# A change to a kernel

A Trainium2 kernel in raw Bass. Each change is traced through the code before it is run; then its result is given, and at the end why.

## The inputs

From the reference program:

~~~python
D_MODEL = 1024
BATCH = 1
SEQ = 2048
DEPTH = 1
DEC_BATCH = 8
DEC_SEQ = 16
PAST_LEN = 1024
CHUNK = 64
N_BAND = 8
A_WIN = N_BAND * CHUNK
D_MIX = D_MODEL
GROUP_W = D_MIX // 4
H_A = 4
DH_A = GROUP_W // H_A
REL_CLIP = 128
H_B = 4
DH_B = GROUP_W // H_B
H_C = 4
P_C = GROUP_W // H_C
G_C = 2
N_C = 128
CONV_C = 4
XBC_W = GROUP_W + 2 * G_C * N_C
G_D = 4
DG_D = GROUP_W // G_D
SPAT = 128
D_FF = ((8 * D_MODEL // 3 + 127) // 128) * 128
CONV_F = 3
IN_SIZES = (GROUP_W, GROUP_W, GROUP_W, GROUP_W, GROUP_W, GROUP_W, GROUP_W, H_B, H_B, GROUP_W, XBC_W, H_C, GROUP_W, GROUP_W)
W_IN_COLS = sum(IN_SIZES)
EPS = 1e-6
NEG = -1e30
kernel_name = 'hybrid_chunk_streaming_encoder_step'
~~~

The reference program's inputs, by name, type and shape:

~~~text
x_prompt: float32 [1, 2048, 1024]
x_sample: float32 [8, 16, 1024]
c_prompt: float32 [1, 1024]
c_sample: float32 [8, 1024]
cache_a_k: float32 [1, 8, 512, 4, 64]
cache_a_v: float32 [1, 8, 512, 4, 64]
state_b_c: float32 [1, 8, 4, 64, 64]
state_b_n: float32 [1, 8, 4, 64]
state_b_m: float32 [1, 8, 4]
state_c_ssm: float32 [1, 8, 4, 64, 128]
state_c_conv: float32 [1, 8, 3, 768]
state_ffn_conv: float32 [1, 8, 2, 2816]
w_ada: float32 [1, 1024, 6144]
b_ada: float32 [1, 6144]
g_norm_mix: float32 [1, 1024]
g_norm_ffn: float32 [1, 1024]
w_in: float32 [1, 1024, 3340]
w_out: float32 [1, 1024, 1024]
a_rel_bias: float32 [1, 4, 257]
b_i_bias: float32 [1, 4]
b_f_bias: float32 [1, 4]
b_norm_g: float32 [1, 256]
c_conv_w: float32 [1, 4, 768]
c_conv_b: float32 [1, 768]
c_dt_bias: float32 [1, 4]
c_a_log: float32 [1, 4]
c_d_skip: float32 [1, 4]
c_norm_g: float32 [1, 256]
d_norm_g: float32 [1, 256]
d_w_s: float32 [1, 4, 128, 128]
d_b_s: float32 [1, 4, 128]
f_w_gate: float32 [1, 1024, 2816]
f_w_up: float32 [1, 1024, 2816]
f_conv_w: float32 [1, 3, 2816]
f_conv_b: float32 [1, 2816]
f_w_down: float32 [1, 2816, 1024]
g_final: float32 [1024]
~~~

## The kernel

This version passes the check below. Parts that the changes do not touch are left out, as marked.

~~~python
from contextlib import ExitStack
import concourse.bass as bass
from concourse import mybir
F32 = mybir.dt.float32
F32R = mybir.dt.float32r
ALU = mybir.AluOpType
ACT = mybir.ActivationFunctionType
AX = mybir.AxisListType.X
P = 128
D = 1024
KD = D // P
SEQ = 2048
NT = SEQ // P
NB, TS = 8, 16
GW = 256
H, DH = 4, 64
NSTATE = 128
XW = 768
# ... lines 19 to 24 left out
EPS = 1e-6
# ... lines 26 to 35 left out
        self.engine, self.sem, self.base, self.count, self.per_tile = engine, sem, 0, 0, None
# ... lines 37 to 53 left out
        self.engine = engine
# ... lines 55 to 71 left out
def make_constants(nc, sb, sem):
    c = {
        "ident": sb("ident", [P, P]),
        "ones": sb("ones", [P, P]),
# ... lines 76 to 85 left out
    def program(pool):
# ... lines 87 to 92 left out
        g.memset(c["eps"][:], EPS).then_inc(made, 1)
# ... lines 94 to 115 left out
def rel_bias_rows(nc, sem, A, S, rev, ext):
# ... lines 117 to 119 left out
    def extend(dve):
        dve.wait_ge(s_in, 16)
        nc.vector.tensor_scalar(ext[:, 0:512], rev[:, 0:1].to_broadcast([H, 512]), -1.0, None, ALU.mult).then_inc(s_e, 1)
# ... lines 123 to 141 left out
TOK_W, CHAN_W = sum(w for _, w in TOK_PIECES), 2 * XW
# ... lines 143 to 145 left out
class TokenWeights:
    def __init__(self, A, sem, raw, w_hi, w_lo):
        self.raw = raw
        self.w_hi, self.w_lo = w_hi, w_lo
# ... lines 150 to 153 left out
        at = 0
# ... lines 155 to 157 left out
    def high(self, nc, act, k):
        act.wait_ge(self.s_in[k], 16 * len(TOK_PIECES))
        nc.scalar.activation(self.w_hi[:, k, 0:TOK_W], self.raw[:, k, 0:TOK_W], ACT.Copy).then_inc(self.s_hi, 1)
    def low(self, nc, dve, k):
        dve.wait_ge(self.s_hi, k + 1)
        nc.vector.tensor_tensor(self.w_lo[:, k, 0:TOK_W], self.raw[:, k, 0:TOK_W],
                                self.w_hi[:, k, 0:TOK_W], ALU.subtract).then_inc(self.s_lo, 1)
def projections(nc, sem, A, O, S, c, keep, par, w_hi, w_lo, cd, w_tok, rel_spread, rel_stored, s_first):
# ... lines 166 to 177 left out
    with ExitStack() as ctx:
# ... lines 179 to 197 left out
        w_raw = [raw[:, j * XW:(j + 1) * XW].rearrange("p (n c) -> p n c", c=P) for j in range(3)]
# ... lines 199 to 211 left out
        G = H * NT
        gr = raw[0:G, 912:912 + 10 * P].rearrange("p (r t) -> p r t", r=10)
# ... lines 214 to 221 left out
        gates, gates_s, dt, col, dec = (par[n] for n in ("gates", "gates_s", "dt", "col", "dec"))
# ... lines 223 to 260 left out
        def _(sp):
# ... lines 262 to 275 left out
            def load_w(m):
# ... lines 277 to 281 left out
                for first, w in CHAN_PIECES[half]:
                    src = w_view[k][:, first:first + w].rearrange("p (n c) -> p n c", c=P)
                    sp.dma_start(w_raw[m % NRAW][:, at:at + w // P, :], src).then_inc(s_wraw[m % NRAW], 16)
# ... lines 285 to 352 left out
            for g in range(NGR):
# ... lines 354 to 372 left out
                if g == 2:
                    sp.wait_ge(s_gd, GATE_ROWS_DONE)
                    sp.wait_ge(s_ga, GATE_EXP_DONE)
                    for r, row in enumerate((R_NMX, R_CS, R_E + 3, R_E)):
                        for h in range(H):
                            sp.dma_start(S["bc"][:, r, h, :], gr[h * NT:(h + 1) * NT, row, :]).then_inc(s_gst, 16)
# ... lines 379 to 389 left out
        def _(act):
# ... lines 391 to 428 left out
            def w_high(m):
# ... lines 430 to 435 left out
                a.activation(w_hi[:, k, half * XW:(half + 1) * XW].rearrange("p (n c) -> p n c", c=P), w_raw[m % NRAW], ACT.Copy).then_inc(s_whi, 1)
# ... lines 437 to 515 left out
            for g in range(NGR):
                for u in range(CU):
# ... lines 518 to 536 left out
                    if g == 2 and u == 3:
                        act.wait_ge(s_gd, GATE_ROWS_DONE)
                        a.activation(gr[:, R_E:R_E + 5, :], gr[:, R_E:R_E + 5, :], ACT.Exp).then_inc(s_ga, 1)
# ... lines 540 to 565 left out
        def _(dve):
# ... lines 567 to 621 left out
            def w_low(m):
# ... lines 623 to 667 left out
            def late_columns(q):
                dve.wait_ge(s_lcol, q + 1)
                ks = slice(q % 2 * 4, q % 2 * 4 + 4)
                cols = aux[:, 0:4 * NS].rearrange("p (k s) -> p k s", k=4)
                if q < 2:
                    v.tensor_copy(keep["ffn_shift"][:, ks, :], cols).then_inc(s_lkeep, 1)
# ... lines 674 to 695 left out
            def gate_scans():
# ... lines 697 to 700 left out
                v.tensor_tensor_scan(gr[:, R_NB, :], one, ap[:, 1, :], 0.0, ALU.mult, ALU.add).then_inc(s_gd, 1)
                v.tensor_tensor_scan(gr[:, R_CS, :], one, ap[:, 2, :], 0.0, ALU.mult, ALU.add).then_inc(s_gd, 1)
                dve.wait_ge(s_gd, 7)
                v.tensor_tensor(gr[:, R_A, :], ap[:, 0, :], gr[:, R_NB, :], ALU.add).then_inc(s_gd, 1)
                dve.wait_ge(s_gd, 8)
                v.tensor_tensor_scan(gr[:, R_MX, :], gr[:, R_A, :], gr[:, R_A, :], NEG, ALU.max, ALU.max).then_inc(s_gd, 1)
# ... lines 707 to 717 left out
            def gate_args():
# ... lines 719 to 721 left out
                v.tensor_scalar(gr[:, R_MX, :], gr[:, R_MX, :], m0[:, 0:1], None, ALU.max).then_inc(s_gd, 1)
                dve.wait_ge(s_gd, 14)
                v.tensor_scalar(gr[:, R_E, :], gr[:, R_MX, :], m0[:, 0:1], -1.0, ALU.subtract, ALU.mult)
                v.tensor_tensor(gr[:, R_E + 1, :], gr[:, R_NB, :], gr[:, R_MX, :], ALU.subtract)
                v.tensor_scalar(gr[:, R_E + 2, :], gr[:, R_A, :], gr[:, R_MX, P - 1:P], None, ALU.subtract)
                v.tensor_copy(gr[:, R_E + 3, :], gr[:, R_CS, :])
                v.tensor_scalar(gr[:, R_E + 4, :], gr[:, R_CS, :], gr[:, R_CS, P - 1:P], -1.0, ALU.subtract, ALU.mult
                                ).then_inc(s_gd, 1)
                v.tensor_scalar(gr[:, R_NMX, :], gr[:, R_MX, :], -1.0, None, ALU.mult).then_inc(s_gd, 1)
                dve.wait_ge(s_gd, 16)
                v.tensor_scalar(gr[:, R_NB, :], gr[:, R_CS, :], -1.0, None, ALU.mult).then_inc(s_gd, 1)
            def gate_decays():
                dve.wait_ge(s_ga, GATE_EXP_DONE)
                v.tensor_scalar(diag[:, 0, :], c["ident"][0:G, 0:G], gr[:, R_E, P - 1:P], None, ALU.mult).then_inc(s_gd, 1)
                v.tensor_scalar(diag[:, 1, :], c["ident"][0:G, 0:G], gr[:, R_E + 3, P - 1:P], None, ALU.mult).then_inc(s_gd, 1)
            def gate_keep():
                dve.wait_ge(s_gp, 4)
                v.tensor_copy(col[:], aux[:, 0:5 * G].rearrange("p (r g) -> p r g", r=5)).then_inc(s_gd, 1)
                v.tensor_copy(dec[:], f_ps[:, 256:256 + 2 * G].rearrange("p (r g) -> p r g", r=2)).then_inc(s_gd, 1)
                dve.wait_ge(s_gd, GATE_ROWS_DONE + 4)
                v.tensor_tensor(col[:, C_WC, :], col[:, C_WC, :], dt[:].rearrange("p h i -> p (h i)"), ALU.mult).then_inc(s_gd, 1)
                dve.wait_ge(s_gd, GATE_ROWS_DONE + 5)
            v.tensor_copy(repeat.rearrange("k (b t) -> k b t", b=NB), spread(c["ident"][0:TS, 0:TS], 1, NB)).then_inc(s_set, 1)
# ... lines 745 to 755 left out
            for n in range(NTT):
# ... lines 757 to 769 left out
                if n == LASTN:
                    for k in range(KD):
                        chan_low(0, k)
                    for m in range(2 * KD):
                        w_low(m)
# ... lines 775 to 818 left out
        def _(pe):
# ... lines 820 to 827 left out
            def product(dst, n, k, u):
                at, w = UNITS[u]
                j = n % 2
                for a, b in ((th_hi, w_hi), (th_hi, w_lo), (th_lo, w_hi)):
                    last = t.matmul(dst, a[j][:, k, :], b[:, k, at:at + w], start=(k == 0 and a is th_hi and b is w_hi),
# ... lines 833 to 884 left out
            def set_up():
# ... lines 886 to 892 left out
            def project_first():
                pe.wait_ge(s_lo, 1)
                for k in range(KD):
# ... lines 896 to 900 left out
                    if k == 1:
                        set_up()
# ... lines 903 to 918 left out
            def chan_unit(g, u):
# ... lines 920 to 925 left out
                cols = slice(u * P, (u + 1) * P)
                for k in range(KD):
# ... lines 928 to 935 left out
                    t.matmul(dst, w_hi[:, k, cols], hi, start=(k == 0), stop=False)
                    t.matmul(dst, w_hi[:, k, cols], lo, start=False, stop=False)
                    last = t.matmul(dst, w_lo[:, k, cols], hi, start=False, stop=(k == KD - 1))
# ... lines 939 to 958 left out
            for g in range(NGR):
                for u in range(CU):
# ... lines 961 to 985 left out
                    if g == 1 and u == 11:
                        pe.wait_ge(s_gd, 9)
                        for r, row in enumerate((R_MX, R_NB)):
                            last = t.transpose(f_ps[0:1, r * G:(r + 1) * G], gr[:, row, P - 1:P], c["ident"][0:G, 0:G])
# ... lines 990 to 994 left out
                    if g == 2 and u == 8:
                        pe.wait_ge(s_ga, GATE_EXP_DONE)
                        pe.wait_ge(s_gd, GATE_ROWS_DONE + 2)
                        for r, row in enumerate((R_E + 1, R_E + 2, R_E + 4, R_A, R_NB)):
                            t.transpose(aux[:, r * G:(r + 1) * G], gr[:, row, :], c["ident"][0:G, 0:G])
                        for r in range(2):
                            last = t.matmul(f_ps[:, 256 + r * G:256 + (r + 1) * G], c["ones"][0:G, :], diag[:, r, :], start=True,
# ... lines 1002 to 1014 left out
C_FLOOR, C_WB, C_WC, C_A, C_NCS = range(5)
# ... lines 1016 to 1037 left out
def modulation(nc, sem, A, S, c, const_program, keep, par, cd, w_in):
    with ExitStack() as ctx:
        _, ps = new_pools(nc, ctx)
        JS = (4, 5, 0, 1, 2, 3)
        NG, GROUPS = len(JS), COL_GROUPS
# ... lines 1043 to 1113 left out
        def _(dve):
# ... lines 1115 to 1124 left out
            nc.vector.tensor_copy(to_who[0][:], fold[:, 0:1].to_broadcast([P, P])).then_inc(s_fold, 1)
# ... lines 1126 to 1201 left out
ROWS = 8
R_INTER, R_FLOOR, R_WB, R_CS, R_WC, R_A, R_NCS, R_DT = range(ROWS)
def sample_stage(nc, sem, A, O, S, c, par, w_raw, k_turned, w_hi, w_lo, p_stored, s_first, m_first):
    NG = NB // 2
    SB = HIST + TS
    with ExitStack() as ctx:
        sb, ps = new_pools(nc, ctx, "s_")
        W1 = DH + 1
        k_in = w_raw[:].rearrange("p b (n d) -> p b n d", n=NPAST)
# ... lines 1211 to 1223 left out
        row_par, m0, gc, skip = par["row"], par["m0"], par["gc"], par["skip"]
        cst = sb("cst", [P, 2, NB, W1])
        n_out, hst = sb("n_out", [NB, GW]), sb("hst", [P, NG, H, P])
# ... lines 1227 to 1231 left out
        col = sb("col", [P, ROWS, H])
        dec, dec_c, dec_h = sb("dec", [P, 2 * H, P]), sb("dec_c", [P, 2, NB]), sb("dec_h", [P, NG, H])
# ... lines 1234 to 1243 left out
        yz, ssc, rsc_m, rsc = sb("yz", [P, GW]), sb("ssc", [P, 1]), sb("rsc_m", [P, 1]), sb("rsc", [P, 1])
        y = sb("y", [P, 2 * GW])
        m = ps("m", [P, 8, 512])
        B_T, B_S, B_Q, B_E, B_X, B_B = 0, 2, 4, 5, 6, 7
# ... lines 1248 to 1254 stand in the diff
            cb_done cb_kept qk_done ssm_turned ssm_kept qc_done qct_kept qc_turned qc_kept yi_done yit_kept yi_turned yi_kept
            dec_args dec_exp weights nums_done ys_done v1_made v1w_made xd_made xsk_made xwl_made vws_done vws_used
            yb_var rstd_b yz_done sq_c rstd_c ready dve act pool stored decays_kept c_scaled h_scaled c_ps h_ps c_added
            h_added m_done n_turned n_kept n_back n_out""".split()
        E = {n: sem("s_" + n) for n in names}
        s_k, s_v = [sem(f"s_k_loaded{b}") for b in range(NB)], [sem(f"s_v_loaded{j}") for j in range(NG)]
        block = ctx.enter_context(nc.Block())
        def half(h):
            return slice(h % 2 * DH, h % 2 * DH + DH)
        @block.sync
        def _(sp):
# ... lines 1266 to 1270 left out
            sp.dma_start(tok[:], S["tok"][SEQ:SEQ + P, :]).then_inc(E["mix_in"], 16)
            sp.dma_start(xc[:], S["xc"][:, :, SEQ:SEQ + P]).then_inc(E["mix_in"], 16)
            sp.dma_start(qt[:], S["qb"][:, :, SEQ:SEQ + P]).then_inc(E["mix_in"], 16)
            sp.dma_start(qa[:], S["qa"][:, :, SEQ:SEQ + P]).then_inc(E["att_in"], 16)
            sp.dma_start(k_new[:], S["ka"][:, :, SEQ:SEQ + P]).then_inc(E["att_in"], 16)
            sp.dma_start(v_new[:], S["v"][SEQ:SEQ + P, :].rearrange("(b t) n -> t b n", b=NB)).then_inc(E["att_in"], 16)
# ... lines 1277 to 1279 left out
            for h in range(H):
                sp.dma_start(cst[half(h), h // 2, :, 0:DH], A["state_b_c"][0, :, h].rearrange("b d e -> d b e")
                             ).then_inc(E["cst_loaded"], 16)
# ... lines 1283 to 1288 left out
            for k in range(KD):
                sp.dma_start(w_raw[:, k, :], w_view[k]).then_inc(E["w_loaded"], 16)
# ... lines 1291 to 1295 left out
            def store_ya(j):
                sp.wait_ge(E["ya_done"], j + 1)
                for b2 in range(2):
                    rows = slice((2 * j + b2) * TS, (2 * j + b2 + 1) * TS)
# ... lines 1300 to 1304 left out
            for h in range(H):
                sp.dma_start(O["s_b_c"][0, :, h].rearrange("b d e -> d b e"), cst[half(h), h // 2, :, 0:DH]
# ... lines 1307 to 1317 left out
        def _(pe):
# ... lines 1319 to 1351 left out
            def attend(j):
# ... lines 1353 to 1355 left out
                for n in range(NPAST + 1):
                    for b2 in range(2):
                        b, rows = 2 * j + b2, slice(b2 * DH, (b2 + 1) * DH)
# ... lines 1359 to 1363 left out
            def turn_ssm():
                pe.wait_ge(s_first.s_ssm, 16 * NB)
                pe.wait_ge(E["n_kept"], 2)
                for g in range(NG):
                    if g == 1:
                        pe.wait_ge(E["xs_kept"], 1)
                    elif g >= 2:
                        pe.wait_ge(E["ssm_kept"], g - 1)
                    for h in range(H):
                        last = t.transpose(m[:, (B_B, B_X)[g % 2], h * P:(h + 1) * P], ssm[:, g, h, :], ident[:])
                    last.then_inc(E["ssm_turned"], 1)
            def old_c():
                pe.wait_ge(E["cst_loaded"], 16 * H)
                pe.wait_ge(E["n_kept"], 2)
                pe.wait_ge(E["ssm_kept"], NG)
                for h in range(H):
                    for b in range(NB):
                        at = h // 2 * P + b * TS
                        last = t.matmul(m[0:W1, (B_X, B_B)[h % 2], at:at + TS], cst[half(h), h // 2, b, :],
                                        qt[half(h), h // 2, b * TS:(b + 1) * TS], start=True, stop=True)
                last.then_inc(E["qc_done"], 1)
            def old_h():
                pe.wait_ge(E["ssm_kept"], NG)
                pe.wait_ge(E["kb_kept"], 1)
                pe.wait_ge(E["cb_kept"], 1)
                for b in range(NB):
                    for h in range(H):
                        at = h // 2 * P + b * TS
                        last = t.matmul(m[half(h), B_E, at:at + TS], hst[:, b // 2, h, b % 2 * DH:(b % 2 + 1) * DH],
# ... lines 1393 to 1438 left out
            pe.wait_ge(E["mix_in"], 48)
# ... lines 1440 to 1497 left out
            for a in range(2):
                last = t.transpose(m[0:NB, B_Q, a * P:(a + 1) * P], cst[:, a, :, DH], ident[:])
# ... lines 1500 to 1502 left out
        def _(act):
# ... lines 1504 to 1536 left out
            for g in range(NG):
                act.wait_ge(E["ssm_turned"], g + 1)
                a.activation(hst[:, g], m[:, (B_B, B_X)[g % 2], :].rearrange("p (h n) -> p h n", h=H), ACT.Copy
                             ).then_inc(E["ssm_kept"], 1)
# ... lines 1541 to 1558 left out
            a.activation(dec[:], dec[:], ACT.Exp).then_inc(E["dec_exp"], 1)
# ... lines 1560 to 1571 left out
            act.wait_ge(E["w_loaded"], 16 * KD)
            act.wait_ge(E["scores"], NG)
            for k in range(KD - 1, KD - 3, -1):
                a.activation(w_hi[:, k, :], w_raw[:, k, :], ACT.Copy).then_inc(E["w_high"], 1)
            keep_probs(3)
            for k in range(KD - 3, -1, -1):
                a.activation(w_hi[:, k, :], w_raw[:, k, :], ACT.Copy).then_inc(E["w_high"], 1)
# ... lines 1579 to 1581 left out
        def _(pool):
# ... lines 1583 to 1586 left out
            pool.wait_ge(E["mix_in"], 48)
            p_stored(pool)
            step(g.memset(v1[:, :, DH:W1], 1.0))
            step(g.tensor_tensor(v1[:, :, 0:DH], tok[:, T_VB:T_VB + GW].rearrange(heads, h=H),
                                 c["ones"][:, 0:1].unsqueeze(2).to_broadcast([P, H, DH]), ALU.mult))
# ... lines 1592 to 1595 left out
            g.tensor_tensor(xsk[:], xsv, spread(skip[:], 2, DH), ALU.mult).then_inc(E["xsk_made"], 1)
            pool.wait_ge(E["cols_kept"], 1)
            g.tensor_tensor(xdt[:], xsv, spread(col[:, R_DT, :], 2, DH), ALU.mult).then_inc(E["xd_made"], 1)
            g.tensor_tensor(v1w[:], v1[:], spread(col[:, R_WB, :], 2, W1), ALU.mult).then_inc(E["v1w_made"], 1)
            g.tensor_tensor(xwl[:], xsv, spread(col[:, R_WC, :], 2, DH), ALU.mult).then_inc(E["xwl_made"], 1)
# ... lines 1601 to 1610 left out
            def scale_c(n):
                g.tensor_tensor(cst[:, n], cst[:, n], spread(dec_c[:, n, :], 2, W1), ALU.mult).then_inc(E["c_scaled"], 1)
# ... lines 1613 to 1624 left out
            pool.wait_ge(E["ssm_turned"], NG)
# ... lines 1626 to 1641 left out
        def _(dve):
# ... lines 1643 to 1664 left out
            def add_c(n):
# ... lines 1666 to 1669 left out
                to = cst[:, a, 4 * q:4 * q + 4, :]
# ... lines 1671 to 1690 left out
            for lo, hi in segments:
                ins = v.tensor_tensor_scan(nb[:, lo:hi], c["ones"][0:H, lo:hi], soft[:, 0, lo:hi], 0.0, ALU.mult, ALU.add)
            step(ins)
            step.settle()
            for lo, hi in segments:
                ins = v.tensor_tensor_scan(arg[:, 3, lo:hi], c["ones"][0:H, lo:hi], u_in[:, 0, lo:hi], 0.0, ALU.mult, ALU.add)
# ... lines 1697 to 1709 left out
            step(v.tensor_tensor(streams(arg[:, 4, :]), spread(arg[:, 3, TS - 1:P:TS], 2, TS), streams(arg[:, 3, :]),
                                 ALU.subtract))
            step.settle()
            step(v.tensor_tensor(m0[:], mx[:, TS - 1:P:TS], nb[:, TS - 1:P:TS], ALU.subtract))
            step.settle()
# ... lines 1715 to 1720 stand in the diff
                for r in range(2):
                    part = slice(r * DH, (r + 1) * DH)
                    v.tensor_copy(q_blk[part, :, pair, r, :], qa[part, pair, :].rearrange("p (b t) -> p b t", b=NB)
                                  ).then_inc(E["q_blocks"], 1)
            dve.wait_ge(E["n_turned"], 1)
            for r in range(2):
                v.tensor_copy(cst[half(r), :, :, DH], m[half(r), B_B, 0:NB * H].rearrange("p (b a r) -> p r a b", b=NB, r=2)[:, r]
# ... lines 1728 to 1743 left out
            v.tensor_copy(col[:], m[:, B_E, 0:ROWS * H].rearrange("p (r h) -> p r h", r=ROWS)).then_inc(E["cols_kept"], 1)
            ends_ps = m[:, B_E, 32:32 + 2 * NB * H].rearrange("p (h n b) -> p h n b", h=H, n=2)
            for r in range(2):
                part = slice(r * DH, (r + 1) * DH)
                v.tensor_copy(dec_c[part], ends_ps[part, r:H:2, 0, :]).then_inc(E["decays_kept"], 1)
            for r in range(2):
                part = slice(r * DH, (r + 1) * DH)
                v.tensor_copy(dec_h[part], ends_ps[part, :, 1, r:NB:2].rearrange("p h g -> p g h")).then_inc(E["decays_kept"], 1)
            dve.wait_ge(E["cols_kept"], 1)
            for n, r in enumerate((R_A, R_NCS)):
                for h in range(H):
                    at = h % 2 * 256 + n * P
                    ins = v.tensor_scalar(dec[:, n * H + h, :], m[:, B_X + h // 2, at:at + P], col[:, r, h:h + 1], 0.0,
# ... lines 1757 to 1760 left out
            step(v.tensor_tensor(nums[:], qc[:], spread(col[:, R_INTER, :], 2, W1), ALU.mult))
            yz3 = yz[:].rearrange(heads, h=H)
            dve.wait_ge(E["yi_kept"], 1)
            step(v.tensor_tensor(yz3, yi[:].rearrange(heads, h=H), spread(col[:, R_CS, :], 2, DH), ALU.mult))
            dve.wait_ge(E["dec_exp"], 1)
            dve.wait_ge(E["qk_done"], 2)
            step(v.tensor_tensor(dec[:], dec[:], spread(c["tri_s"][:], 1, 2 * H), ALU.mult))
            step.settle()
            v.tensor_tensor(wt[:], m[:, B_Q, :].rearrange("p (h t) -> p h t", h=H), dec[:, 0:H, :], ALU.mult).then_inc(E["weights"], 1)
            dve.wait_ge(E["cb_kept"], 1)
            for grp in range(2):
                ins = v.tensor_tensor(gt[:, 2 * grp:2 * grp + 2, :], spread(cbs[:, grp, :], 1, 2),
                                      dec[:, H + 2 * grp:H + 2 * grp + 2, :], ALU.mult)
# ... lines 1774 to 1782 left out
            step(v.tensor_tensor(den[:], den[:], col[:, R_FLOOR, :], ALU.max))
# ... lines 1784 to 1799 left out
            v.tensor_scalar(var[:], d2[:], 1.0 / DH, EPS, ALU.mult, ALU.add).then_inc(E["yb_var"], 1)
# ... lines 1801 to 1825 left out
            for k in range(KD - 1, 3, -1):
                dve.wait_ge(E["w_high"], KD - k)
                v.tensor_tensor(w_lo[:, k, :], w_raw[:, k, :], w_hi[:, k, :], ALU.subtract).then_inc(E["w_low"], 1)
def mixers(nc, sem, A, O, S, c, keep, par, w_raw, w_hi, w_lo, m_first, ffn_first):
# ... lines 1830 to 1833 left out
    with ExitStack() as ctx:
        sb, ps = new_pools(nc, ctx, "m_")
        sb("first_space", [P, m_first.words])
        gc, skip_col = par["gc"], par["skip_col"]
# ... lines 1838 to 1842 left out
        skip = sb("skip", [P, 2, P])
# ... lines 1844 to 1858 left out
        hst = sb("hst", [P, H, DH])
        dec_c = sb("dec_c", [P, 2, NT])
        gate, prod = sb("gate", [P, D]), sb("prod", [P, D])
        xr, h2 = [sb(f"xr{j}", [P, D]) for j in range(2)], sb("h2", [P, KD, P])
        wt, cst = sb("wt", [P, H, P]), sb("cst", [P, 2, W1])
        m = ps("m_ps", [P, 8, 512])
        flat = m[:].rearrange("p b n -> p (b n)")
        B_P, B_PV, B_O, B_G, B_H = 3, 4, 5, 6, 7
        names = """scores odd_tail odd_scores xs_turned y_turned kb_turned cb_done qk_done out_done probs_turned pv_done nums_done ys_done states_ps
# ... lines 1868 to 1874 stand in the diff
            (m_first.s_q, "q"), (m_first.s_tok, "tok"), (m_first.s_xc, "xc"), (m_first.s_bc, "bc")))
        s_v, s_x = ([sem(f"m_{n}_loaded{j}") for j in range(2)] for n in ("v", "x"))
        s_x2 = [sem(f"m_x2_stored{j}") for j in range(2)]
        def blocks(i):
            return min(i + 1, NPAST + 1)
# ... lines 1880 to 1891 left out
        def _(sp):
            def cols(i):
                return slice(i * P, (i + 1) * P)
# ... lines 1895 to 1929 left out
            def store_x(mm):
                rows = slice(SEQ, SEQ + P) if mm == 0 else cols(mm - 1)
                sp.wait_ge(E["x2_done"], 2 * mm + 2)
                sp.dma_start(S["x2"][rows, :], xr[mm % 2][:]).then_inc(s_x2[mm % 2], 16)
            def store_h2(mm):
                rows = slice(SEQ, SEQ + P) if mm == 0 else cols(mm - 1)
# ... lines 1936 to 1949 left out
            def store_states():
                for h in range(H):
                    part, a = slice(h % 2 * DH, h % 2 * DH + DH), h // 2
                    sp.dma_start(O["p_b_c"][0, 0, h], cst[part, a, 0:DH]).then_inc(E["finals"], 16)
                    sp.dma_start(O["p_b_n"][0, 0, h:h + 1].rearrange("h d -> d h"), cst[part, a, DH:W1],
                                 allow_slow_non_contiguous=True).then_inc(E["finals"], 16)
                sp.wait_ge(E["ssm_kept"], 1)
# ... lines 1957 to 1968 left out
            for n in range(NM + 1):
# ... lines 1970 to 1974 left out
                if n == 0:
                    sp.wait_ge(E["out_read"], 2)
                    sp.dma_start(gate[:], S["mix_gate"][:, 0, :]).then_inc(E["gate_loaded"], 16)
# ... lines 1978 to 1999 left out
        def _(pe):
            t = nc.tensor
            ident = c["ident"][:]
            def half(h):
                return slice(h % 2 * DH, h % 2 * DH + DH)
# ... lines 2005 to 2013 left out
            def scores(i, a):
                nk = blocks(i)
                first = (i - nk + 1) * P
                j, even, odd = i % 2, slice(0, DH), slice(DH, P)
# ... lines 2018 to 2089 left out
            def out_part(mm, hf, ks):
                for q in ks:
# ... lines 2092 to 2096 left out
                    elif hf == 0 and q == 4:
                        pe.wait_ge(E["w_out_low"], 4)
# ... lines 2099 to 2101 left out
                    cs = slice(hf * 512, hf * 512 + 512)
                    t.matmul(m[:, B_O, :], yt_hi[:, k, :], w_hi[:, k, cs], start=(q == 0), stop=False)
                    t.matmul(m[:, B_O, :], yt_hi[:, k, :], w_lo[:, k, cs], start=False, stop=False)
                    last = t.matmul(m[:, B_O, :], yt_lo[:, k, :], w_hi[:, k, cs], start=False, stop=(q == KD - 1))
                    if hf and q == 5:
                        last.then_inc(E["ya_used"], 1)
                if ks[-1] == KD - 1:
# ... lines 2109 to 2133 left out
            def turn_h2(mm, half_):
# ... lines 2135 to 2141 left out
                    pe.wait_ge(E["weights"], mm + 2)
                else:
                    pe.wait_ge(E["h2_half"], 2 * mm)
                for k in range(4):
                    last = t.transpose(m[:, (B_G, B_H)[half_], k * P:(k + 1) * P], prod[:, (4 * half_ + k) * P:(4 * half_ + k + 1) * P],
# ... lines 2147 to 2152 stand in the diff
                pe.wait_ge(E["max_done"], H * (i + 1))
                for a in range(2):
                    for r in range(2):
                        t.matmul(m[:, r, a * W1:(a + 1) * W1], wt[:, 2 * a + r, :], v1[:, 2 * a + r, :], start=True, stop=False)
                    for r in range(2):
                        part = slice(r * DH, r * DH + DH)
                        last = t.matmul(m[:, r, a * W1:(a + 1) * W1], qs[part, a, :], cst[part, a, :], start=False, stop=True)
# ... lines 2160 to 2165 stand in the diff
                for g in range(2):
                    at = g * P
                    t.matmul(m[:, 2, at:at + P], xc[j][:, g, :], skip[:, g, :], start=True, stop=False)
                    for r in range(2):
                        h = 2 * g + r
                        sl = slice(at + r * DH, at + (r + 1) * DH)
                        t.matmul(m[:, 2, sl], bc[j][:, 8 + h, :], hst[:, h, :], start=False, stop=False)
# ... lines 2173 to 2183 left out
                    last = t.matmul(m[:, 0, 256 + g * P:256 + (g + 1) * P], xs_b[:, GW + g * P:GW + (g + 1) * P],
                                    xwl[:, 2 * g:2 * g + 2, :].rearrange("p h d -> p (h d)"), start=True, stop=True)
                last.then_inc(E["states_ps"], 1)
            def turn_states():
                pe.wait_ge(E["states_done"], NT)
# ... lines 2189 to 2196 stand in the diff
                if on:
                    turn_xs(i)
                    scores(i, 0)
                    turn_kb(i)
                if o is not None:
# ... lines 2202 to 2243 left out
        def _(act):
# ... lines 2245 to 2281 left out
            act.dma_start(gate[:], S["mix_gate"][:, 1, :]).then_inc(E["gate_loaded"], 16)
# ... lines 2283 to 2331 left out
        def _(pool):
# ... lines 2333 to 2341 left out
            def prepare_rows(i):
# ... lines 2343 to 2346 left out
                for gr in range(2):
                    ins = g.tensor_tensor(bc[j][:, 8 + 2 * gr:10 + 2 * gr, :], bc[j][:, 8 + 2 * gr:10 + 2 * gr, :],
                                          spread(xc[j][:, 4 + gr, :], 1, 2), ALU.mult)
                ins.then_inc(E["decayed_c"], 1)
            def prepare_values(i):
# ... lines 2352 to 2357 left out
                g.tensor_tensor(v1[:, :, 0:DH], tok[j][:, T_VB:T_VB + GW].rearrange(heads, h=H),
                                c["ones"][:, 0:1].unsqueeze(2).to_broadcast([P, H, DH]), ALU.mult).then_inc(E["v1_made"], 1)
                g.tensor_tensor(qs[:], qb[j][:], inter[j][:], ALU.mult).then_inc(E["q_scaled"], 1)
                pool.wait_ge(E["v1_made"], i + 1)
                g.tensor_tensor(v1w[:], v1[:], spread(col_of(C_WB, i), 2, W1), ALU.mult).then_inc(E["v1w_made"], 1)
            def col_of(r, i):
                return par["col"][:, r, :].rearrange("p (h i) -> p h i", h=H)[:, :, i]
            g.memset(v1[:, :, DH:W1], 1.0).then_inc(E["setup_pool"], 1)
            pool.wait_ge(E["setup_pool"], 1)
# ... lines 2367 to 2372 stand in the diff
                    pool.wait_ge(E["sq2"], q + 1)
                    rstd(rs2[:], rs2_m[:], ss2[:], H + 1, "rstd_2")
                if i is None:
                    continue
                pool.wait_ge(E["xs_kept"], i + 1)
# ... lines 2378 to 2391 left out
        def _(dve):
# ... lines 2393 to 2396 left out
            def add_columns(i):
                dve.wait_ge(E["masked"], i + 1)
                cols = par["col"][:, C_A:C_NCS + 1, :].rearrange("p n (h i) -> p n h i", h=H)[:, :, :, i]
# ... lines 2400 to 2412 left out
            def yt_low(mm, hf):
                dve.wait_ge(E["yt_hi"], 2 * mm + hf + 1)
                k0 = 4 if hf == 0 else 2 if mm else 0
                at, ks = k0 % 4 * P, slice(k0, 4 * (2 - hf))
                v.tensor_tensor(yt_lo[:, ks, :], m[:, (B_P, B_G)[hf], at:512].rearrange("p (k t) -> p k t", t=P), yt_hi[:, ks, :],
# ... lines 2418 to 2441 left out
            def gated(mm, hf):
                dve.wait_ge(E["out_done"], 2 * mm + hf + 1)
                if hf == 0:
                    dve.wait_ge(E["gate_loaded"], 16 if mm == 0 else 32)
# ... lines 2446 to 2448 left out
                cs = slice(hf * 512, hf * 512 + 512)
# ... lines 2450 to 2452 left out
            def sample_half(hf):
                ks = slice(hf * 4, hf * 4 + 4)
                dve.wait_ge(E["h2_turned"], hf + 1)
                to = h2[:, ks, :].rearrange("p k (b t) -> p k b t", b=NB)
                step(v.tensor_tensor(to, m[:, (B_G, B_H)[hf], :].rearrange("p (k b t) -> p k b t", k=4, b=NB),
                                     spread(keep["ffn_scale"][:, ks, 1:], 3, TS), ALU.mult))
                step.settle()
                v.tensor_tensor(to, to, spread(keep["ffn_shift"][:, ks, 1:], 3, TS), ALU.add).then_inc(E["h2_half"], 1)
            def normalise_b(i):
                floor = pairs(par["col"][:, C_FLOOR, :].rearrange("p (h i) -> p h i", h=H)[:, :, i])
# ... lines 2463 to 2476 left out
                step(v.scalar_tensor_tensor(d2[:], den[:], EPS, den[:], ALU.mult, ALU.mult))
# ... lines 2478 to 2495 left out
                out = y[i % 2][:, GW:2 * GW].rearrange("p (a r d) -> p r a d", a=2, r=2)
                ob = tok[i % 2][:, T_OB:T_OB + GW].rearrange("p (a r d) -> p r a d", a=2, r=2)
                v.tensor_tensor(out, hb[:].rearrange("p (r a) d -> p r a d", r=2), ob, ALU.mult).then_inc(E["yb_done"], 1)
            def finish_c(i):
                dve.wait_ge(E["rstd_c"], i + 1)
# ... lines 2501 to 2506 stand in the diff
                                           ALU.mult, ALU.add)
                for h in range(H):
                    ins = v.scalar_tensor_tensor(hst[:, h, :], hst[:, h, :], par["dec"][:, 1, h * NT + i:h * NT + i + 1],
# ... lines 2510 to 2533 stand in the diff
                if on:
                    largest(i, 0)
                    largest(i, 1)
                    make_gt(i)
# ... lines 2538 to 2546 left out
                if o == NT:
                    dve.wait_ge(E["ssm_turned"], 1)
                    v.tensor_copy(wt[0:DH], m[0:DH, 0, :].rearrange("p (h n) -> p h n", h=H)).then_inc(E["ssm_kept"], 1)
# ... lines 2550 to 2576 left out
class SampleFirst:
    def __init__(self, nc, ctx, sem, A, S):
        self.A, self.S, self.rel_stored = A, S, None
# ... lines 2580 to 2585 left out
    def load(self, sp, part):
        if part < NB:
            half_ = slice(part % 2 * DH, part % 2 * DH + DH)
            sp.dma_start(self.ssm[half_, part // 2], self.A["state_c_ssm"][0, part].rearrange("h p n -> p h n")
                         ).then_inc(self.s_ssm, 16)
        elif part < NB + 2:
            r = part - NB
            sp.dma_start(self.n_rows[:, r * DH:(r + 1) * DH], self.A["state_b_n"][0].rearrange("b h d -> (b h) d")
                         ).then_inc(self.s_n, 16)
        else:
            b2 = part - NB - 2
            if b2 == 0:
                self.rel_stored(sp)
            sp.dma_start(self.bias_in[b2 * DH:(b2 + 1) * DH, :], rel_tile(self.S, slice(0, TS), slice(0, HIST + TS)).rearrange(
                "t h j -> h t j")).then_inc(self.s_bias, 16)
class MixerFirst:
# ... lines 2602 to 2611 left out
    def wide(self, act, S):
        act.dma_start(self.band[:], rel_tile(S, slice(0, P), slice(0, BAND))).then_inc(self.s_band, 16)
# ... lines 2614 to 2626 left out
def feed_forward_tiles(nc, ctx):
# ... lines 2628 to 2632 left out
    for name in ("w_hi", "w_lo"):
# ... lines 2634 to 2652 left out
    tile("part", [P, 4, HALF])
# ... lines 2654 to 2685 left out
class FirstLoads:
    def __init__(self, nc, A, S, F, c, sem):
        self.nc, self.A, self.S, self.F, self.c = nc, A, S, F, c
# ... lines 2689 to 2704 left out
        for n, (k, at) in enumerate(((0, 0), (0, HALF), (4, 0), (4, HALF))):
# ... lines 2706 to 2711 left out
        t, ident = self.nc.tensor, self.c["ident"]
# ... lines 2713 to 2731 left out
    def sums_and_low(self, dve, bank):
# ... lines 2733 to 2743 left out
        v.tensor_tensor(F["w_lo"][:, 0:2 * BLK], F["raw_g"][0][:], F["w_hi"][:, 0:2 * BLK], ALU.subtract).then_inc(self.w1_lo, 1)
# ... lines 2745 to 2749 left out
    def high_w1_b21(self, act):
        act.wait_ge(self.raw_g[0], 16)
        self.nc.scalar.activation(self.F["w_hi"][:, 0:2 * BLK], self.F["raw_g"][0][:], ACT.Copy).then_inc(self.w1_hi, 1)
# ... lines 2753 to 2759 left out
def feed_forward(nc, sem, A, O, S, c, F, ffn_first, m_stored):
    with ExitStack() as ctx:
# ... lines 2762 to 2767 left out
        h_hi, h_lo, w_hi, w_lo, raw_g, raw_u, sums, part, mid, mid_raw = (
            F[n] for n in ("h_hi", "h_lo", "w_hi", "w_lo", "raw_g", "raw_u", "sum", "part", "mid", "mid_raw"))
# ... lines 2770 to 2775 left out
        d_hi, d_lo = ([w[:, j * D:(j + 1) * D] for j in range(2)] for w in (w_hi, w_lo))
        m_hi, m_lo = ([w[:, (4 + j) * BLK:(4 + j) * BLK + HALF] for j in range(2)] for w in (w_hi, w_lo))
# ... lines 2778 to 2808 left out
        s_lhi, s_llo, s_lmhi, s_lmlo, s_lused = (sem("last_" + n) for n in ("w_hi", "w_lo", "mid_hi", "mid_lo", "used"))
# ... lines 2810 to 2847 left out
        def group(w, g):
            return w[:, {1: slice(0, 2 * BLK), 2: slice(2 * BLK, 4 * BLK), 3: slice(4 * BLK, 6 * BLK), 4: slice(6 * BLK, 7 * BLK)}[g]]
# ... lines 2850 to 2860 left out
        def _(sp):
# ... lines 2862 to 2879 left out
            def store_sums(f):
                for g in (2, 3):
                    sp.wait_ge(s_lo[g], f + 1)
                    for n, w in enumerate((w_hi, w_lo)):
                        sp.dma_start(sums_at(f, 2 * n + g - 2), group(w, g).bitcast(F32)).then_inc(s_sst[g - 2], 16)
            def load_sums(s, f):
                n = f + s * KF
                for g, free in ((2, P5), (3, P3)):
# ... lines 2888 to 2893 left out
                    for m, w in enumerate((w_hi, w_lo)):
# ... lines 2895 to 3248 left out
        def _(act):
            a_ = nc.scalar
            def high(s, q, j, g, opening=False):
# ... lines 3252 to 3263 left out
                a_.activation(group(w_hi, g), raw_group(s, q, g, j), ACT.Copy).then_inc(s_hi[g], 1)
            def copy_tap(f):
                a_.activation(tap[:], at_f(taps, f), ACT.Copy).then_inc(s_tap, 1)
            def keep_p1(s, n, j):
# ... lines 3268 to 3271 left out
                a_.activation(part[:, 0, 0:w], bank[j][0][:, 0:w], ACT.Copy).then_inc(s_p1, 1)
            def unit(s, q, j):
# ... lines 3274 to 3288 left out
                a_.activation(part[:, 1, 0:w], A_[:, 0:w], ACT.Copy).then_inc(s_u2, 1)
# ... lines 3290 to 3294 left out
                a_.activation(part[:, 2, 0:w], C_[:, 0:w], ACT.Copy).then_inc(s_p5, 1)
# ... lines 3296 to 3351 left out
            def pair_high(s, k, part_):
# ... lines 3353 to 3361 left out
                else:
                    act.wait_ge(s_tadd, k * 4 + (16 * s + 4))
                    a_.activation(at_k(3, 7), part[:, :, 0:h], ACT.Copy).then_inc(s_thi, 1)
# ... lines 3365 to 3459 left out
        def _(dve):
            v = nc.vector
            own = Steps(dve, s_dve)
            def low(s, q, j, g):
# ... lines 3464 to 3467 left out
                v.tensor_tensor(group(w_lo, g), raw_group(s, q, g, j), group(w_hi, g), ALU.subtract).then_inc(s_lo[g], 1)
# ... lines 3469 to 3482 left out
            def sum_22(n, w, a_bank):
# ... lines 3484 to 3487 left out
                v.tensor_tensor(part[:, 3, 0:w], a_bank[:, 0:w], part[:, 2, 0:w], ALU.add).then_inc(s_c22, 1)
            def unit(s, q, j):
# ... lines 3490 to 3499 left out
                v.tensor_tensor(g_buf[:, 2:2 + w], D_[:, 0:w], part[:, 0, 0:w], ALU.add).then_inc(s_c11, 1)
# ... lines 3501 to 3526 left out
                v.tensor_tensor(g_buf[:, 2 + w:2 + prompt], C_[:, 0:here], part[:, 1, 0:here], ALU.add).then_inc(s_c12, 1)
# ... lines 3528 to 3555 left out
                v.tensor_tensor(mid[j][:, w:2 * w], part[:, 3, 0:w], gate_on[:, w:2 * w], ALU.mult).then_inc(s_mid, 1)
# ... lines 3557 to 3571 left out
            def pair_step(s, k, part_):
# ... lines 3573 to 3593 left out
                else:
                    dve.wait_ge(s_thi, k * 2 + (8 * s + 2))
                    v.tensor_tensor(at_k(h_lo, 3, 7), part[:, :, 0:h], at_k(h_hi, 3, 7), ALU.subtract).then_inc(s_tlo, 1)
# ... lines 3597 to 3656 left out
            def finish_halves():
                dve.wait_ge(s_lss, 1)
                v.tensor_scalar(mean[:, 0:1], ss[:, 2:3], 1.0 / D, EPS, ALU.mult, ALU.add).then_inc(s_lmean, 1)
# ... lines 3660 to 3752 left out
    par = {name: sb("par_" + name, shape) for name, shape in {
        "gd": [P, GW], "gb": [P, GW], "gate_bias": [P, 3 * H], "na": [P, H], "taps": [P, 5, KX],
        "row": [H, 6], "m0": [H, NB], "gc": [P, GW], "skip": [P, H], "skip_col": [P, 2],
        "gates": [P, 3 * H, NT], "gates_s": [P, 3 * H], "dt": [P, H, NT], "col": [P, 5, H * NT], "dec": [P, 2, H * NT]}.items()}
# ... lines 3757 to 3773 left out
def kernel_body(nc, A, O):
    with ExitStack() as ctx:
# ... lines 3776 to 3778 left out
        S = {name: nc.dram_tensor("scratch_" + name, shape, F32, kind="Internal").ap() for name, shape in {
            "ht": (P, KD, T), "tok": (T, T_W), "v": (T, GW), "qa": (P, 2, T), "ka": (P, 2, T), "qb": (P, 2, T),
            "xc": (P, KX, T), "y_s": (P, 3 * GW), "bc": (NT, 4, H, P), "mix_gate": (P, 2, D),
            "h2t": (P, KD, T), "x2": (T, D), "mid": (P, KF, T), "sums": (KF, P, 4 * D), "ffn_gate": (P, 2, D), "rel_row": (H, 768), "rel": (H, P, 768)}.items()}
# ... lines 3783 to 3787 left out
        with ExitStack() as first:
            sb1, _ = new_pools(nc, first)
            par = params(nc, sem, sb1)
            with ExitStack() as second:
                sb2, _ = new_pools(nc, second)
                with ExitStack() as overlaid:
                    sb3, _ = new_pools(nc, overlaid)
                    w_raw = [sb3(f"w_in_raw_{n}", [P, KD, TOK_W]) for n in ("hi", "lo")][1]
                w_hi, w_lo = (sb2(f"w_in_{n}", [P, KD, TOK_W], F32R) for n in ("hi", "lo"))
# ... lines 3797 to 3800 left out
                w_tok = TokenWeights(A, sem, w_raw, w_hi, w_lo)
                rel_spread, rel_stored = modulation(nc, sem, A, S, c, const_program, keep, par, cd, w_tok)
                p_stored = projections(nc, sem, A, O, S, c, keep, par, w_hi, w_lo, cd, w_tok, rel_spread, rel_stored, s_first)
# ... lines 3804 to 3858 left out
~~~

## The check

Each version is built for the chip and then run in the instruction-level simulator with its race detector on. The run must end, and the outputs must be finite and agree with the reference within bounds. A version can fail by a data race, a semaphore race, a deadlock, NaN or inf, wrong values, a read of memory that it has not written, or a refusal by the build. The simulator fills memory that was never written with NaN and refuses most reads of bytes that still belong to an earlier tile.

## Change 1, to the kernel above

~~~diff
--- before.py
+++ after.py
@@ -1248,7 +1248,7 @@
         flat = m[:].rearrange("p b n -> p (b n)")
         scored = flat[:, B_S * 512:B_S * 512 + SB]
         own_ps, o_ps = m[0:TS, B_S + 1, 0:P], m[:, B_S + 1, P:P + GW]
-        names = """att_in mix_in cst_loaded w_loaded w_high w_low
+        names = """floors att_in mix_in cst_loaded w_loaded w_high w_low
             k_turned k_kept q_blocks bias_made head_made scores max_done prob_done probs_turned prob_kept own_kept pv_done
             out_masked out_read inv_made head_scaled ya_done q_zero
             gates_turned rows_in softplus args exps rows_done cols_turned cols_kept kb_turned kb_kept xs_turned xs_kept
@@ -1715,6 +1715,8 @@
             v.tensor_scalar(row_par[:, 5:6], row_par[:, 4:5], -1.0, None, ALU.mult).then_inc(E["args"], 1)
             dve.wait_ge(E["args"], 1)
             v.tensor_copy(head_inv[:], head[:]).then_inc(E["m_done"], 1)
+            floors = par["col"][:, C_FLOOR, :]
+            v.scalar_tensor_tensor(floors, floors, EPS, floors, ALU.mult, ALU.mult).then_inc(E["floors"], 1)
             dve.wait_ge(E["att_in"], 48)
             dve.wait_ge(E["q_zero"], 1)
             for pair in range(2):
@@ -1868,7 +1870,7 @@
             h2_turned xs_kept kb_kept yt_hi yt_lo prob_done prob_kept dec_added dec_exp sq_c sq2 xn2 h2_half max_done weights
             w_out_low gt_made out_read x2_done nums_read yb_var yz_done yb_done yc_done states_done normed ya_high ya_low ya_used masked decayed_c
             q_scaled v1_made v1w_made xdt_made xwl_made rstd_b rstd_c rstd_2 h2_stored finals
-            skip_made setup_dve setup_pool dve act pool gate_loaded ssm_turned ssm_kept""".split()
+            set_up setup_dve setup_pool dve act pool gate_loaded ssm_turned ssm_kept""".split()
         E = {n: sem("m_" + n) for n in names}
         s_k = [m_first.s_k] + [sem(f"m_k_loaded{j}") for j in range(1, 4)]
         s_q, s_tok, s_xc, s_bc = ([first, sem(f"m_{n}_loaded1")] for first, n in (
@@ -2147,6 +2149,8 @@
                                        ident)
                 last.then_inc(E["h2_turned"], 1)
             def nums(i):
+                if i == 0:
+                    pe.wait_ge(E["set_up"], 1)
                 pe.wait_ge(E["weights"], i + 1)
                 pe.wait_ge(E["v1_made"], i + 1)
                 pe.wait_ge(E["q_scaled"], i + 1)
@@ -2160,6 +2164,8 @@
                 last.then_inc(E["nums_done"], 1)
             def ys(i):
                 j = i % 2
+                if i == 0:
+                    pe.wait_ge(E["set_up"], 4)
                 pe.wait_ge(E["gt_made"], i + 1)
                 pe.wait_ge(E["xdt_made"], i + 1)
                 pe.wait_ge(E["decayed_c"], i + 1)
@@ -2189,8 +2195,6 @@
                 for h in range(H):
                     last = t.transpose(m[0:DH, 0, h * P:(h + 1) * P], hst[:, h, :], ident)
                 last.then_inc(E["ssm_turned"], 1)
-            pe.wait_ge(E["skip_made"], 2)
-            pe.wait_ge(E["setup_dve"], 3)
             for n in range(NM + 1):
                 i, o, q = n if n < NT else None, n if n < NM else None, n - 1 if n else None
                 on = i is not None
@@ -2367,6 +2371,15 @@
             pool.wait_ge(E["setup_dve"], 1)
             prepare_rows(0)
             prepare_values(0)
+            g.memset(cst[:], 0.0).then_inc(E["set_up"], 1)
+            g.memset(hst[:], 0.0).then_inc(E["set_up"], 1)
+            for gr in range(2):
+                g.tensor_tensor(skip[:, gr, :], c["ident"][:], skip_col[:, gr:gr + 1].to_broadcast([P, P]), ALU.mult
+                                ).then_inc(E["set_up"], 1)
+            for r in range(2):
+                part = slice(r * DH, (r + 1) * DH)
+                g.tensor_tensor(dec_c[part], par["dec"][part, 0, :].rearrange("p (a r i) -> p r a i", a=2, r=2)[:, r],
+                                c["ones"][part, 0:1].unsqueeze(2).to_broadcast([DH, 2, NT]), ALU.mult).then_inc(E["set_up"], 1)
             for n in range(NM + 1):
                 i, q = n if n < NT else None, n - 1 if n else None
                 if q is not None:
@@ -2501,6 +2514,8 @@
                 v.scalar_tensor_tensor(y[i % 2][:, 2 * GW:3 * GW], yz[:], rsc[:, 0:1], gc[:], ALU.mult, ALU.mult
                                        ).then_inc(E["yc_done"], 1)
             def next_states(i):
+                if i == 0:
+                    dve.wait_ge(E["set_up"], 6)
                 dve.wait_ge(E["states_ps"], i + 1)
                 for a in range(2):
                     v.scalar_tensor_tensor(cst[:, a, :], cst[:, a, :], dec_c[:, a, i:i + 1], m[:, 0, a * W1:(a + 1) * W1],
@@ -2510,24 +2525,16 @@
                                                  m[:, 0, 256 + h * DH:256 + (h + 1) * DH], ALU.mult, ALU.add)
                 ins.then_inc(E["states_done"], 1)
             v.tensor_scalar(mask[:], c["tri"][:], 1.0, -NEG, ALU.subtract, ALU.mult).then_inc(E["setup_dve"], 1)
-            v.memset(cst[:], 0.0).then_inc(E["setup_dve"], 1)
-            v.memset(hst[:], 0.0).then_inc(E["setup_dve"], 1)
-            floors = par["col"][:, C_FLOOR, :]
-            v.scalar_tensor_tensor(floors, floors, EPS, floors, ALU.mult, ALU.mult).then_inc(E["setup_dve"], 1)
-            for r in range(2):
-                v.tensor_copy(dec_c[r * DH:(r + 1) * DH], par["dec"][r * DH:(r + 1) * DH, 0, :].rearrange(
-                    "p (a r i) -> p r a i", a=2, r=2)[:, r]).then_inc(E["setup_dve"], 1)
-            for g in range(2):
-                v.tensor_scalar(skip[:, g, :], c["ident"][:], skip_col[:, g:g + 1], None, ALU.mult).then_inc(E["skip_made"], 1)
             dve.wait_ge(m_first.s_band, 16)
             v.memset(band[0:64, :, BAND - 64:BAND], -NEG).then_inc(E["setup_dve"], 1)
             v.memset(band[64:128, :, 0:64], -NEG).then_inc(E["setup_dve"], 1)
-            dve.wait_ge(E["setup_dve"], 8)
-            for k in range(2):
-                v.tensor_tensor(w_lo[:, k, :], w_raw[:, k, :], w_hi[:, k, :], ALU.subtract).then_inc(E["w_out_low"], 1)
+            def low_weights(ks):
+                for k in ks:
+                    v.tensor_tensor(w_lo[:, k, :], w_raw[:, k, :], w_hi[:, k, :], ALU.subtract).then_inc(E["w_out_low"], 1)
+            low_weights((0,))
             add_columns(0)
-            for k in range(2, 4):
-                v.tensor_tensor(w_lo[:, k, :], w_raw[:, k, :], w_hi[:, k, :], ALU.subtract).then_inc(E["w_out_low"], 1)
+            low_weights((1, 2, 3))
+            dve.wait_ge(E["setup_dve"], 3)
             for n in range(NM + 1):
                 i, o, q = n if n < NT else None, n if n < NM else None, n - 1 if n else None
                 on = i is not None
~~~

### Trace

1. Hunks in order.
- a. sample_stage: new semaphore `floors`.
- b. sample_stage DVE: in-place `scalar_tensor_tensor` on `par["col"][:, C_FLOOR, :]` (SBUF, [128, 64]), incrementing `floors`.
- c. mixers: semaphore `skip_made` is replaced by `set_up`.
- d. PE `nums(0)` waits `set_up` >= 1.
- e. PE `ys(0)` waits `set_up` >= 4.
- f. PE loses the waits `skip_made` >= 2 and `setup_dve` >= 3 before its loop.
- g. Pool gains six instructions after `prepare_values(0)`: memset `cst`, memset `hst`, two writes of `skip`, two writes of `dec_c`, each +1 on `set_up`.
- h. DVE `next_states(0)` waits `set_up` >= 6.
- i. DVE loses both memsets, the floors op, the `dec_c` copies and the `skip` writes; the wait `setup_dve` >= 8 becomes >= 3 and moves behind `add_columns(0)`; `low_weights` runs k=0, then `add_columns(0)`, then k=1,2,3.

2. New counts of `setup_dve`. Old: mask 1, `cst` 2, `hst` 3, floors 4, `dec_c` 5 and 6, band memsets 7 and 8, matching the old wait for 8. New: mask 1, band memsets 2 and 3, matching the new wait for 3. The Pool's `pool.wait_ge(E["setup_dve"], 1)` still means the mask. No printed wait asks for more than 3.

3. Counts of `set_up`, all from the Pool queue: `cst` 1, `hst` 2, `skip` 3 and 4, `dec_c` 5 and 6. `nums(0)` reads `cst[part, a, :]` and waits for 1. `ys(0)` reads `skip[:, g, :]` and `hst[:, h, :]` and waits for 4. `next_states(0)` reads `dec_c`, `cst`, `hst` and waits for 6. Can another increment meet these waits? The Trainium skill's "GPSIMD Engine Reference" states that an instruction completes when all eight cores are done, and that cores may start the next instruction early; each core still works through the instructions in order, so the fourth cannot complete on all cores before the first three have. `dec_c[part]` covers 64 partitions only, but idle cores still send a dummy request. One engine alone increments, so the counts are unambiguous.

4. Deadlock? The six Pool instructions stand behind `prepare_rows(0)` and `prepare_values(0)`, which PE's `nums(0)` and `ys(0)` already needed through `v1_made`, `q_scaled` and `decayed_c`. They carry no wait of their own, so the waits in d, e and h add no cycle. The removed waits can only release PE earlier.

5. Legality on the Pool. All operands are SBUF: `cst`, `hst`, `skip`, `dec_c`, `c["ident"]`, `c["ones"]`, `skip_col`, `par["dec"]`. Shapes: `skip[:, gr, :]` is [128,128], as is the broadcast. `par["dec"][part, 0, :]` has 64 elements per partition, split a=2, r=2, i=16; `[:, r]` gives [64, 2, 16], equal to `dec_c[part]` and to the broadcast [DH, 2, NT]. For r=1 all three operands start at partition 64. Multiplying by one reproduces the old copy; head 2a+r lands at slot a of half r as before. The allocation of `skip` is printed without F32R, so no rounded-producer question appears.

6. Neighbours on the Pool. The new instructions write bytes that neither `prepare_values(0)` nor each other reads. Their inputs `par["dec"]` and `skip_col` come from earlier stages, and were read by DVE at the head of this block with no printed wait. Do `cst`, `hst`, `skip`, `dec_c` overlay sample-stage tiles with stores in flight? The DVE wrote them at block start without a printed wait; the Pool writes them later than the mask, so after a point the DVE has passed (`setup_dve` >= 1). Any wait DVE made before the mask is inherited through that semaphore.

7. Floors moved to sample_stage. `col` is written in `gate_keep` of projections, an earlier block. Does sample_stage read `par["col"]`? Its own `col` is `sb("col", [P, ROWS, H])`, a different tile; no printed line there touches `par["col"]`. The op runs once, as before, giving EPS times floor squared. The preceding DVE instruction writes `head_inv`, the following ones `q_blk`: no overlap. `floors` is never waited on. The reader is `normalise_b` on DVE in the next block. Many waited DVE steps follow in sample_stage, and the block end separates the stages; `col` itself crosses blocks from DVE writer to DVE and Pool readers the same way. How the block end orders work is not printed. The Pool reads rows C_WB and C_WC only, `add_columns` rows C_A and C_NCS, disjoint from row 0.

8. Removed PE waits. `skip_made` >= 2 implied all DVE work before it: mask, `cst`, `hst`, floors, `dec_c`, `skip`. It did not cover the band memsets, which came after. PE's printed reads of `cst`, `hst`, `skip` are now covered by d and e. Does PE read `mask`? The `masked` increment sits among the Pool's names and the Pool waits `setup_dve` 1, which suggests the Pool reads it; the body of `scores` is left out. Did the waits also hold PE's first PSUM writes back? The DVE work they covered touched no PSUM. `turn_states` waits `states_done` NT, which follows `next_states(0)` and its wait for 6.

9. DVE wait moved behind `add_columns(0)`. Previously `setup_dve` >= 8 preceded the `w_lo` subtractions and `add_columns(0)`. The subtractions read `w_raw`, `w_hi` and write `w_lo`: nothing of band or mask. `add_columns(0)` waits `masked` >= 1 and reads `par["col"]` rows 3 and 4; its remaining lines (2400 to 2412) are left out. If it read `mask`, the order would come through `masked`, which the Pool gives after waiting for the mask. The band memsets follow `dve.wait_ge(m_first.s_band, 16)`, and the wait for 3 still stands before the loop that holds `largest(i, 0)`. Who reads `band` is left out; PE had no wait covering it in the old code either, apart from chains through later DVE work, which are still behind the memsets.

10. `w_out_low`. Old order k=0,1,2,3; new order k=0,1,2,3, counts 1 to 4. `pe.wait_ge(E["w_out_low"], 4)` keeps its meaning. `w_hi` came from the sample stage.

11. Later trips. For i=1 to 15 the `if i == 0` waits are skipped; each engine passed them at i=0. `next_states(0)` writes `cst` and `hst` after count 6 and after `states_ps` 1, so the memsets precede it. Does DVE touch `cst`, `hst`, `dec_c` or `skip` before `next_states(0)`? No printed line does. `store_states` comes after the last trip.

12. Weighing. Every moved write has a wait in front of its first printed reader, with counts that match, and no cycle or illegal operand was found. The riskiest new access is PE's read of `hst` and `skip` in `ys(0)`, closed by `pe.wait_ge(E["set_up"], 4)`. Residual risk lies in the unwaited `floors` write crossing the block end, the one additional semaphore, and unprinted readers of `mask` or `band`. The forecast is a pass.

Verdict before the run: it passes the check (chance of passing: 80 in 100).

### Result

The version failed with a data race.

~~~text
RaceCondition: Serialization hazard (Pool instruction with Q7 core 4 reading SBUF partitions 64-79 then Pool instruction with Q7 core 0 reading SBUF partitions 64-79): the earlier instruction is Pool instruction #147 and engine Pool is only synchronized with Pool instructions through #141 when the current instruction issues; two Q7 cores both reading, or both writing, the same 16 SBUF partitions at the same time can corrupt data and hang the Pool engine (seen on trn2 hardware). Make the Pool engine wait for the earlier instruction's completion before it issues the current one.
Earlier instruction:
I-12372 :  PL TensorTensor out=[dt.float32@m_skip_set+128:[[256, 128], [1, 128]]] in=[dt.float32@ident_set:[[128, 128], [1, 128]], dt.float32@par_skip_col_set+1:[[2, 128], [0, 128]]] op=AluOpType.mult  update:S[m_set_up]++1
Current instruction:
I-12374 :  PL TensorTensor out=[dt.float32@m_dec_c_set+2048:[[32, 64], [1, 32]]] in=[dt.float32@par_dec_set+8208:[[128, 64], [32, 2], [1, 16]], dt.float32@ones_set+8192:[[128, 64], [0, 2], [0, 16]]] op=AluOpType.mult  update:S[m_set_up]++1
~~~

## Trying a fix

The message pairs two Pool instructions. #147, the second `skip` write, covers 128 partitions, so core 4 reads partitions 64-79. The current one is the `dec_c[part]` write with r=1: its operands start at partition 64, so core 0 reads 64-79. Pool's last own wait, `v1_made` in `prepare_values(0)`, covers only through #141, and nothing later makes the queue wait. The change set this off by moving the `dec_c` copies from DVE to Pool. A repair has to wait on Pool for the full-width work before r=1, and for r=1 before the next full-width instruction, likely in the loop after `xs_kept`, where core 4 serves 64-79 again. Waiting on `set_up` after each half, for 5 and then 6, supplies both and leaves the work on Pool.

~~~diff
--- before.py
+++ after.py
@@ -2381,4 +2381,5 @@
                 g.tensor_tensor(dec_c[part], par["dec"][part, 0, :].rearrange("p (a r i) -> p r a i", a=2, r=2)[:, r],
                                 c["ones"][part, 0:1].unsqueeze(2).to_broadcast([DH, 2, NT]), ALU.mult).then_inc(E["set_up"], 1)
+                pool.wait_ge(E["set_up"], 5 + r)
             for n in range(NM + 1):
                 i, q = n if n < NT else None, n - 1 if n else None
~~~

`set_up` reaches 5 only after both memsets, both `skip` writes and the r=0 half, so #147 is finished before r=1 issues; the wait for 6 guards the loop. Both counts come from instructions already issued by Pool, so no cycle arises, and no increment or byte of space is added. The risk left is a second fault the first one hid: the moved floors write, or a left-out reader of `mask` or `band`. These look sound as far as printed. Chance of passing: 85 in 100.

The patched version passed the check.

The run confirms that waits on Pool remove the reported hazard and that the moved floors write passes; the patched version was not run on a chip. The patch cures the fault and keeps the whole change. The wait for 5 also waits for the r=0 half, where a wait for 4 would cover the `skip` writes, so that overlap is given up. The wait for 6 rests on left-out loop lines, and neither wait was tested alone.

## Why change 1 failed

The deciding rule comes from the message: two Q7 cores must not both read, or both write, the same 16 SBUF partitions at once, whatever the tensors. The passing kernel did these copies on DVE, where no Q7 core works. The Trainium skill's "GPSIMD Engine Reference" agrees that consecutive Pool instructions are no barrier between cores. The message reports corruption and hangs on trn2 (not run here).

The trace in hindsight. Step 6 went wrong: "The new instructions write bytes that neither `prepare_values(0)` nor each other reads." That is true of the bytes, but it assumed that neighbours on the Pool conflict only through shared data. Step 5 held the deciding fact, "For r=1 all three operands start at partition 64", and used it only for shapes. Step 3 cited the warning that cores start the next instruction early and applied it only to semaphore counts. Which core serves those partitions was never asked.

The counts for `setup_dve` (8, then 3) and `set_up` (1 to 6) hold. Step 7's "rows C_WB and C_WC only" goes beyond the printed lines of the mixers' Pool program, which show a read of C_WB alone and leave others out. Step 12's "Every moved write has a wait in front of its first printed reader" rests, for the `floors` write, on the waited DVE steps that follow it in sample_stage (step 7), since the semaphore `floors` itself is never waited on; the patched version passed with it unchanged. Step 12 also called PE's read in `ys(0)` the riskiest new access and left the order among the Pool's own instructions out of its residual risks.

To carry over. The Q7 cores are counted from the start partition of an operand. When work moves to the Pool, compare the start partitions of its operands with those of the Pool instructions before and after it. Where two different cores would both read, or both write, the same 16 partitions, the Pool needs a wait that covers the earlier instruction, or an explicit drain, before it issues the later one, even where they share no tensor.
